# A change to a kernel

A Trainium2 kernel in Tile. Each change is traced through the code before it is run; then its result is given, and at the end why.

## The inputs

From the reference program:

~~~python
D_MODEL = 1024
BATCH = 1
SEQ = 256
DEPTH = 2
N_A_LAYERS = DEPTH // 2
N_B_LAYERS = DEPTH - N_A_LAYERS
ALPHA = (2.0 * DEPTH) ** 0.25
BETA = (8.0 * DEPTH) ** -0.25
LN_EPS = 1e-5
ROPE_THETA = 10000.0
NEG = -1e30
RET_HEADS = 4
RET_DK = D_MODEL // RET_HEADS
RET_DV = 2 * RET_DK
RET_CHUNK = 128
NSA_HEADS = 16
NSA_GROUPS = 4
NSA_REP = NSA_HEADS // NSA_GROUPS
NSA_DH = D_MODEL // NSA_HEADS
KV_W = NSA_GROUPS * NSA_DH
CMP_LEN = 32
CMP_STRIDE = 16
CMP_HIDDEN = 256
SLC_BLOCK = 64
SLC_TOPK = 16
WINDOW = 512
Q_BLOCK = 128
FORCE_BONUS = 1e3
N_EXPERTS = 16
N_EXPERT_GROUPS = 4
EXPERTS_PER_GROUP = N_EXPERTS // N_EXPERT_GROUPS
TOP_K = 2
D_EXPERT = 512
kernel_name = 'hybrid_retnet_nsa_moe'
~~~

The reference program's inputs, by name, type and shape:

~~~text
x: float32 [1, 256, 1024]
ret_w_in: float32 [1, 1024, 6144]
ret_w_out: float32 [1, 2048, 1024]
nsa_w_kv: float32 [1024, 1536]
cmp_pe_k: float32 [32, 64]
cmp_pe_v: float32 [32, 64]
cmp_k_w1: float32 [2048, 256]
cmp_k_w2: float32 [256, 64]
cmp_v_w1: float32 [2048, 256]
cmp_v_w2: float32 [256, 64]
nsa_w_in: float32 [1, 1024, 1072]
nsa_w_out: float32 [1, 1024, 1024]
router_w: float32 [1024, 16]
router_b: float32 [16]
moe_w_gate: float32 [2, 16, 1024, 512]
moe_w_up: float32 [2, 16, 1024, 512]
moe_w_down: float32 [2, 16, 512, 1024]
ln_mix_g: float32 [2, 1024]
ln_mix_b: float32 [2, 1024]
ln_ffn_g: float32 [2, 1024]
ln_ffn_b: float32 [2, 1024]
~~~

## The kernel

This version passes the check below. Parts that the changes do not touch are left out, as marked.

~~~python
from contextlib import ExitStack
import numpy as np
import concourse.bass as bass
import concourse.tile as tile
from concourse import mybir
from concourse.bass import ds
F32 = mybir.dt.float32
F32R = mybir.dt.float32r
BF16 = mybir.dt.bfloat16
I32 = mybir.dt.int32
AF = mybir.ActivationFunctionType
ALU = mybir.AluOpType
AX = mybir.AxisListType
PSUM = bass.MemoryType.PSUM
P = 128
ALPHA = float(np.float32(4.0 ** 0.25))
EPS = 1e-5
# ... lines 18 to 24 stand in the diff
N_RET, N_NSA = 32, 18
C_ID, C_TRI, C_IOTA, C_TIE, C_RANK, C_RV, C_N = 0, 128, 256, 320, 336, 352, 353
R_COS, R_SIN, R_DEC, R_N = 0, 256, 512, 512 + 4 * 384
N_CQ, N_SQ, N_CK, N_SK, N_M0, N_M1, N_M2, N_N = 0, 64, 192, 256, 384, 656, 784, 1056
W_RT, W_GT, W_K2, W_V2, W_PK, W_PV, W_LN, W_N = 0, 128, 512, 640, 768, 784, 800, 864
class Weights:
    def __init__(self, tc, ring, stage, srcs, depth, bufs):
        self.nc = tc.nc
        self.stage = stage
        self.srcs, self.bufs = srcs, bufs
        self.free = []
        self.lend(ring, depth, len(srcs))
        self.home = {}
# ... lines 38 to 56 stand in the diff
            self.pending[self.loaded] = {0, 1}
            self.loaded += 1
    def done(self, g):
        self.pending[g // 2].discard(g % 2)
        self.pump()
    def ahead(self, n=99, eng=None):
        while n and self.next < 2 * len(self.srcs) and self.next // 2 < self.loaded:
            g = self.next
            c, half = divmod(g, 2)
            r = self.raw[c][:, half * 1024:(half + 1) * 1024]
            if self.srcs[c][1][half]:
                self.parts[g] = (r, None)
# ... lines 69 to 76 stand in the diff
                self.staged += 1
                self.done(g)
                n -= 1
            self.next += 1
    def drop(self):
        g, plain = self.held.pop(0)
        if plain:
            self.done(g)
        else:
            self.staged -= 1
    def take(self, k):
        self.ahead()
        hi, lo = self.parts.pop(self.used)
        self.held.append((self.used, lo is None))
        self.used += 1
        v = lambda t: t.rearrange("p (k n) -> p k n", k=k)
        return v(hi), None if lo is None else v(lo)
    def get(self, k):
        while self.held:
            self.drop()
        return self.take(k)
def moe_order():
    o = []
    for e in range(NE + 1):
        if e < NE:
            o += [(e, j) for j in range(4)]
        if e > 0:
            o += [(e - 1, 4), (e - 1, 5)]
    return o
class Trunk:
    def __init__(self, ctx, tc, t, dbg=None):
        self.ctx, self.tc, self.nc, self.t = ctx, tc, tc.nc, t
        self.dbg = dbg or {}
        pool = lambda name, bufs, **k: ctx.enter_context(tc.tile_pool(name=name, bufs=bufs, **k))
# ... lines 111 to 120 stand in the diff
    def dump(self, name, ap):
        if name in self.dbg:
            self.nc.sync.dma_start(self.dbg[name], ap)
    def phase(self, name, **k):
        return self.tc.tile_pool(name=name, bufs=1, reuse_waits="tile", **k)
    def sums(self, pool, name):
        return [[pool.tile([P, 512], F32, tag=f"y{tb}{nh}", name=f"{name}_{tb}{nh}") for nh in range(2)] for tb in range(2)]
    def more_chunks(self, side, l):
        self.extra = self.tc.alloc_tile_pool(name=f"extra{l}", bufs=1, side=side, reuse_waits="tile")
        self.W.lend(self.extra, EXTRA, N_RET + 96 if l == 0 else len(self.W.srcs))
        self.W.pump()
    def right(self, name):
        return self.tc.alloc_tile_pool(name=name, bufs=1, side="right", reuse_waits="tile")
    def bank(self):
        self.nrot += 1
        pool = self.more if self.more is not None and self.nrot % 2 else self.rot
        return pool.tile([P, 512], F32, tag="b", name=f"bank{self.nrot}")
    def hilo(self, hi, lo, src):
        self.nc.scalar.copy(hi, src)
        self.nc.vector.tensor_sub(lo, src, hi.bitcast(F32))
    def setup(self, x):
# ... lines 142 to 147 left out
        self.rb = pp.tile([P, NE], F32, name="rb")
        self.W.pump()
        nc.gpsimd.dma_start(wsm, t["w_small"])
        nc.gpsimd.dma_start(self.rb, t["router_b"][None, :].to_broadcast([P, NE]))
        self.ident = cst[:, C_ID:C_ID + P]
# ... lines 153 to 155 left out
        nc.vector.tensor_copy(self.idb, self.ident)
# ... lines 157 to 159 left out
        self.two = pp.tile([P, 64], F32, name="two")
        nc.vector.tensor_add(self.two, self.ident[:, 0:64], self.ident[:, 64:128])
        nc.scalar.mul(self.ai, self.ident, ALPHA)
# ... lines 163 to 165 left out
    def rsqrt(self, pool, v, name):
        nc = self.nc
        n = v.shape[1]
        new = lambda c: pool.tile([P, n], F32, tag=f"rs_{c}{n}", name=f"{name}_{c}", bufs=2)
        a, d, y, q = new("a"), new("d"), new("y"), new("q")
        nc.vector.tensor_scalar_add(a, v, EPS)
        nc.vector.tensor_scalar(d, v, EPS, -0.5, op0=ALU.add, op1=ALU.mult)
        nc.vector.tensor_scalar(q.bitcast(I32), a.bitcast(I32), 1, None, op0=ALU.logical_shift_right)
        nc.vector.tensor_scalar(y.bitcast(I32), q.bitcast(I32), -1, 0x5F3759DF, op0=ALU.mult, op1=ALU.add)
        for _ in range(3):
            if n == 1:
                nc.vector.scalar_tensor_tensor(q, y, y, d, op0=ALU.mult, op1=ALU.mult)
# ... lines 178 to 180 left out
            nc.vector.scalar_tensor_tensor(y, q, 1.5, y, op0=ALU.add, op1=ALU.mult)
        return y
    def stats(self, pool, blocks, name):
        nc = self.nc
        n, m = len(blocks), len(blocks[0])
        st = pool.tile([P, n, m, 6], F32, tag=f"bn{n}{m}", name=f"{name}_st", bufs=2)
        mv = pool.tile([P, n, 2], F32, tag=f"bnmv{n}", name=f"{name}_mv", bufs=2)
        for i, parts in enumerate(blocks):
            for j, p in enumerate(parts):
                nc.vector.bn_stats(st[:, i, j, :], p)
            nc.vector.bn_aggr(mv[:, i, :], st[:, i])
        return mv, self.rsqrt(pool, mv[:, :, 1], name)
    def transpose_rows(self, src, dst):
        for j in range(0, 8, 2):
            b = self.bank()
            for jj in range(2):
                for tb in range(2):
                    self.nc.tensor.transpose(b[:, jj * 256 + tb * P:jj * 256 + tb * P + P],
                                             src[:, tb, (j + jj) * P:(j + jj + 1) * P], self.ident)
            dst(j, b.rearrange("p (a b) -> p a b", a=2))
    def proj_T(self, xh, xl):
        b = self.bank().rearrange("p (a b) -> p a b", a=2)
        for half in range(2):
            wh, wl = self.W.get(4)
            for kk in range(4):
                k = 4 * half + kk
                for m in range(2):
                    c = slice(m * P, m * P + P)
                    for i, (w, x) in enumerate(((wh, xh), (wh, xl), (wl, xh))):
                        self.nc.tensor.matmul(b[:, m, :], w[:, kk, c], x[:, k, :],
                                              start=(k == 0 and i == 0 and m == 0), stop=(k == 7 and i == 2 and m == 1))
        return b
    def proj(self, xh, xl):
        b = [self.bank(), self.bank()]
        for q in range(4):
            wh, wl = self.W.get(2)
            for kk in range(2):
                k = 2 * q + kk
                for tb in range(2):
                    c = slice(tb * P, tb * P + P)
                    for i, (x, w) in enumerate(((xh, wh), (xl, wh), (xh, wl))):
                        self.nc.tensor.matmul(b[tb], x[:, k, c], w[:, kk, :],
# ... lines 223 to 225 left out
        for tb in range(2):
            for nh in range(2):
                self.nc.tensor.matmul(y[tb][nh], self.ai, x[:, tb, nh * 512:nh * 512 + 512], start=True, stop=False)
    def out_step(self, x, w, y, tb, nh, last=False):
        c, n = slice(tb * P, tb * P + P), slice(nh * 512, nh * 512 + 512)
        for i, (a, b) in enumerate(((0, 0), (1, 0), (0, 1))):
            self.nc.tensor.matmul(y[tb][nh], x[a][:, c], w[b][:, 0, n], start=False, stop=last and i == 2)
    def proj_out(self, xh, xl, y):
        w = self.W.get(1)
        for tb in range(2):
            for nh in range(2):
                self.out_step((xh, xl), w, y, tb, nh)
    def out_tail(self, rows, y):
        while self.W.held:
            self.W.drop()
        ws = []
        def step(tb, nh):
            if not ws:
                ws.extend(self.W.take(1) for _ in rows)
            for i, (x, w) in enumerate(zip(rows, ws)):
                self.out_step(x, w, y, tb, nh, i == len(rows) - 1)
                if tb and nh:
                    self.W.drop()
        return step
    def retention(self, y):
# ... lines 251 to 256 left out
        with self.phase("x") as xp:
# ... lines 258 to 260 left out
            self.transpose_rows(x, lambda j, b: self.hilo(xh[:, j:j + 2, :], xl[:, j:j + 2, :], b))
# ... lines 262 to 273 left out
        def out_T(h, o, sg):
            for pr in range(2):
                b = self.bank().rearrange("p (a b) -> p a b", a=2)
                for d in range(2):
                    for tb in range(2):
                        nc.tensor.transpose(b[:, d, tb * P:tb * P + P],
                                            o[:, tb, (2 * pr + d) * P:(2 * pr + d + 1) * P], self.ident)
                gt = keep.tile([P, 2, 256], F32, tag="gt", name=f"gt{h}{pr}", bufs=1)
                nc.vector.tensor_mul(gt, b, sg[pr])
                self.hilo(gh[:, 2 * pr:2 * pr + 2, :], gl[:, 2 * pr:2 * pr + 2, :], gt)
        def gated(pool, h):
            return [pool.tile([P, 4, 256], F32R, tag=f"g{c}", name=f"g{c}{h}") for c in "hl"]
        prev = None
        for h in range(4):
            q = rope(self.proj_T(xh, xl), f"q{h}")
            if prev is not None:
                gh, gl = gated(keep, h - 1)
# ... lines 291 to 298 left out
            for tb in range(2):
                self.hilo(vh[:, tb, :], vl[:, tb, :], vb[tb])
            if h == 1:
                self.router(pool, 0)
            sb = self.bank()
# ... lines 304 to 312 left out
            self.hilo(smh, sml, sm)
            sg = []
            for pr in range(2):
                gbk = self.proj_T(xh, xl)
                s = keep.tile([P, 2, 256], F32, tag="sg", name=f"sg{h}{pr}", bufs=3)
                nc.scalar.activation(s, gbk, AF.Silu)
                sg.append(s)
            o = keep.tile([P, 2, 512], F32, tag="o", name=f"o{h}")
            obs = []
            for tb in range(2):
                ob = self.bank()
# ... lines 324 to 329 left out
                obs.append(ob)
# ... lines 331 to 336 left out
            for tb, ob in enumerate(obs):
                nc.vector.tensor_scalar(o[:, tb, :], ob, mv[:, tb, 0:1], rs[:, tb:tb + 1], op0=ALU.subtract, op1=ALU.mult)
# ... lines 339 to 342 left out
        gh, gl = gated(out, 3)
# ... lines 344 to 347 left out
    def router(self, pool, l):
        nc, pp = self.nc, self.pp
        wr = self.wsm[:, W_RT:W_RT + 128].rearrange("p (k e) -> p k e", k=8)
        g, b = [self.wsm[:, W_LN + 32 * l + o:W_LN + 32 * l + o + 8].unsqueeze(2).to_broadcast([P, 8, NE]) for o in (0, 8)]
        self.wp = pp.tile([P, 8, NE], F32, tag="wp", name=f"wp{l}")
        self.rsum = pp.tile([P, 2, NE], F32, tag="rsum", name=f"rsum{l}")
        wb = pool.tile([P, 8, NE], F32, name=f"wb{l}")
        su = pool.tile([P, 2, NE], F32, name=f"su{l}")
# ... lines 356 to 361 left out
        b = self.bank()
        nc.tensor.matmul(b[:, 0:2 * NE], one, su.rearrange("p a b -> p (a b)"), start=True, stop=True)
        nc.scalar.copy(self.rsum.rearrange("p a b -> p (a b)"), b[:, 0:2 * NE])
    def mix_norm(self, keep, pool, y, tail, hh, hl, l, acc):
# ... lines 366 to 368 left out
        st = pool.tile([P, 2, 2, 6], F32, name=f"mst{l}")
        mv = pool.tile([P, 2, 2], F32, name=f"mmv{l}")
        ex = pool.tile([P, 2, NE], F32, name=f"ex{l}")
# ... lines 372 to 374 left out
        def bn(tb, nh):
            nc.scalar.copy(half(r, tb, nh), y[tb][nh])
            nc.vector.bn_stats(st[:, tb, nh, :], y[tb][nh])
        def turn(tb, nh):
            b = self.bank()
            for k in range(4):
                nc.tensor.transpose(b[:, k * P:k * P + P], half(r, tb, nh)[:, k * P:k * P + P], self.ident)
            nc.scalar.copy(rT[tb][nh], b.rearrange("p (k t) -> p k t", k=4))
        def logits(tb, nh):
            if nh == 0:
                lg[tb] = self.bank()
            for k in range(4 * nh, 4 * nh + 4):
                nc.tensor.matmul(lg[tb][:, 0:NE], rT[tb][nh][:, k - 4 * nh, :], self.wp[:, k, :], start=(k == 0), stop=(k == 7))
        def dev(tb):
            rs[tb] = self.rsqrt(pool, mv[:, tb, 1:2], f"mx{l}{tb}")
        def minus(tb):
            nc.vector.scalar_tensor_tensor(ex[:, tb, :], self.rsum[:, 0], mv[:, tb, 0:1], lg[tb][:, 0:NE],
                                           op0=ALU.mult, op1=ALU.subtract)
            nc.vector.scalar_tensor_tensor(ex[:, tb, :], ex[:, tb, :], rs[tb], self.rsum[:, 1], op0=ALU.mult, op1=ALU.subtract)
        def norm(tb):
            def scale():
                nc.vector.scalar_tensor_tensor(r[tb], r[tb], mv[:, tb, 0:1], self.gb[:, 0, :],
                                               op0=ALU.subtract, op1=ALU.mult)
            def shift():
                nc.vector.scalar_tensor_tensor(h[tb], r[tb], rs[tb], self.gb[:, 1, :], op0=ALU.mult, op1=ALU.add)
            return scale, shift
        def low(tb):
            (nc.gpsimd if POOL and not tb else nc.vector).tensor_sub(hl[tb], h[tb], hh[tb].bitcast(F32))
        def dummy(f):
            nc.scalar.activation(st[0:1, 0, 0, 0:1], self.ident[0:1, 0:1], f)
# ... lines 405 to 409 left out
        nc.vector.bn_aggr(mv[:, 0, :], st[:, 0])
        dev(0)
        tail(1, 0)
        turn(0, 0)
        turn(0, 1)
# ... lines 415 to 422 left out
        self.W.ahead(POOL1, nc.gpsimd)
        nc.scalar.copy(hh[0], h[0])
        turn(1, 0)
        turn(1, 1)
# ... lines 427 to 431 left out
        nc.vector.bn_aggr(mv[:, 1, :], st[:, 1])
        norms[1][0]()
        low(0)
        self.W.ahead(POOL2, nc.gpsimd)
# ... lines 436 to 440 left out
        dummy(AF.Silu)
        norms[1][1]()
        nc.scalar.copy(hh[1], h[1])
        alpha(1)
        oh, rest = self.route(keep, pool, ex, l)
# ... lines 446 to 449 left out
        return y, oh, rest
    def route(self, keep, pool, ex, l):
        nc, cst = self.nc, self.cst
        aff = keep.tile([P, 2, NE], F32, name=f"aff{l}")
# ... lines 454 to 457 left out
        s = pool.tile([P, 2, NE], F32, name=f"s{l}")
        nc.vector.tensor_tensor(s, aff, self.rb[:, None, :].to_broadcast([P, 2, NE]), op=ALU.add)
        tie = cst[:, C_TIE:C_TIE + 16].rearrange("p (i j) -> p i j", i=4)
        def rank(v, n, name):
# ... lines 462 to 464 left out
            nc.vector.scalar_tensor_tensor(a, a, 2.0 ** 64, tie[:, None, :, :].to_broadcast([P, n, 4, 4]),
                                           op0=ALU.mult, op1=ALU.is_gt)
# ... lines 467 to 471 left out
        nc.vector.scalar_tensor_tensor(top, r1, 2.0, s8, op0=ALU.is_lt, op1=ALU.mult)
# ... lines 473 to 477 left out
        ch = keep.tile([P, 2, NE], BF16, name=f"ch{l}")
        nc.vector.scalar_tensor_tensor(ch.rearrange("p t (g i) -> p (t g) i", g=4), r2.unsqueeze(2).to_broadcast([P, 8, 4]), 1.0, sel,
                                       op0=ALU.is_lt, op1=ALU.mult)
        pb = self.bank()
        nc.tensor.matmul(pb[:, 0:NE], self.trib, ch[:, 0, :], start=True, stop=True)
        nc.tensor.matmul(pb[:, NE:2 * NE], self.oneb, ch[:, 0, :], start=True, stop=False)
        nc.tensor.matmul(pb[:, NE:2 * NE], self.trib, ch[:, 1, :], start=False, stop=True)
        pos = self.pos = keep.tile([P, 2, NE], F32, name=f"pos{l}")
        nc.vector.scalar_tensor_tensor(flat(pos), pb[:, 0:2 * NE], 1.0, flat(ch), op0=ALU.add, op1=ALU.mult)
        def weights():
            cb = self.bank()
            nc.tensor.matmul(cb[:, 0:NE], self.oneb, ch[:, 0, :], start=True, stop=False)
            nc.tensor.matmul(cb[:, 0:NE], self.oneb, ch[:, 1, :], start=False, stop=True)
            cnt = keep.tile([P, 1], F32, name=f"cnt{l}")
            nc.vector.tensor_reduce(cnt, cb[:, 0:NE], axis=AX.X, op=ALU.max)
            self.cnt = keep.tile([P, 1], I32, name=f"cnti{l}")
            nc.vector.tensor_copy(self.cnt, cnt)
            w = self.w = keep.tile([P, 2, NE], F32, name=f"w{l}")
            nc.vector.tensor_mul(w, aff, ch)
            ws = keep.tile([P, 2], F32, name=f"ws{l}")
            nc.vector.tensor_reduce(ws, w, axis=AX.X, op=ALU.add)
            nc.vector.reciprocal(ws, ws)
            nc.vector.tensor_tensor(w, w, ws.unsqueeze(2).to_broadcast([P, 2, NE]), op=ALU.mult)
        return self.one_hot(keep, 0, l), weights
    def one_hot(self, pool, g, l):
        o = pool.tile([P, 2, 4, 64], F32R, tag="oh", name=f"oh{l}_{g}", bufs=1)
        for tb in range(2):
# ... lines 505 to 508 left out
    def experts(self, pool, keep, oh0, rest, hh, hl, y, l):
        nc = self.nc
        iota = self.cst[:, C_IOTA:C_IOTA + 64]
        oh, oT, xT, ws = {0: oh0}, {}, {}, {}
        def gather_step(g, j, b, ps):
            for i, (hx, tb) in ps:
                for jj in range(2):
# ... lines 516 to 524 stand in the diff
                return [lambda j=j: gather_step(g, j, bank(), ps) for j in range(0, 8, 2)]
# ... lines 526 to 543 stand in the diff
            for i in range(2):
                for tb in range(2):
                    pair = oh[g][:, tb, 2 * i:2 * i + 2, :].bitcast(F32).rearrange("p e s -> p (e s)")
                    nc.tensor.transpose(b[:, (2 * i + tb) * P:(2 * i + tb + 1) * P], pair, self.ident)
# ... lines 548 to 628 stand in the diff
                                            pe[:, 0, :].unsqueeze(2).to_broadcast([P, 2, 64]), op=ALU.is_equal)
                    b = self.bank()
                    for j in range(8):
                        n = 0
                        for tb in range(2):
                            for hx in (hh, hl):
                                nc.tensor.matmul(b[:, j * 64:j * 64 + 64], hx[tb][:, j * P:j * P + P], o[:, tb],
                                                 start=(n == 0), stop=(n == 3))
                                n += 1
# ... lines 638 to 711 stand in the diff
            hh, hl = [[pool.tile([P, 1024], F32R, name=f"h{c}{l}{tb}") for tb in range(2)] for c in "hl"]
            with self.phase(f"route{l}") as rp:
                y, oh, rest = self.mix_norm(pool, rp, y, self.out_tail(rows, y), hh, hl, l, acc)
            keep.release()
            with self.phase(f"exp{l}") as ep:
                self.experts(ep, pool, oh, rest, hh, hl, y, l)
                if l == 1:
# ... lines 719 to 721 left out
    def norm_rows(self, pool, y, name):
# ... lines 723 to 725 left out
        nc.vector.scalar_tensor_tensor(mr, mv[:, :, 0], -1.0, rs, op0=ALU.mult, op1=ALU.mult)
        n = pool.tile([P, 2, 1024], F32, tag="xT", name=f"{name}_n", bufs=2)
        for nh in range(2):
            c = slice(nh * 512, nh * 512 + 512)
            nc.scalar.activation(n[:, 0, c], y[0][nh], AF.Identity, bias=mr[:, 0:1], scale=rs[:, 0:1])
            nc.vector.tensor_scalar(n[:, 1, c], y[1][nh], mv[:, 1, 0:1], rs[:, 1:2], op0=ALU.subtract, op1=ALU.mult)
# ... lines 732 to 735 left out
    def next_rows(self, pool, y, res, hTh, hTl):
# ... lines 737 to 740 left out
        for j in range(0, 8, 2):
            b = self.bank().rearrange("p (a b) -> p a b", a=2)
            t = pool.tile([P, 2, 256], F32, tag="nt", name=f"nt{j}", bufs=2)
            for jj in range(2):
                for tb in range(2):
                    nc.tensor.transpose(b[:, jj, tb * P:tb * P + P], n[:, tb, (j + jj) * P:(j + jj + 1) * P], self.ident)
                nc.scalar.activation(t[:, jj], b[:, jj], AF.Identity, bias=self.wsm[:, o + 8 + j + jj:o + 9 + j + jj],
                                     scale=self.wsm[:, o + j + jj:o + 1 + j + jj])
            nc.vector.tensor_copy(hTh[:, j:j + 2, :], t)
            nc.vector.tensor_sub(hTl[:, j:j + 2, :], t, hTh[:, j:j + 2, :].bitcast(F32))
        for tb in range(2):
# ... lines 752 to 756 left out
        for tb in range(2):
# ... lines 758 to 761 left out
    def nsa(self, pool, norm, keep_hT):
# ... lines 763 to 771 left out
        def rope(b, q, tb, n, out, pr):
# ... lines 773 to 777 left out
            nc.vector.tensor_tensor(t1[:, 0:n].rearrange("p h a d -> p (h a) d"),
                                    b.rearrange("p h (a d) -> p (h a) d", a=2),
                                    cos[:, None, :].to_broadcast([P, 2 * n, 32]), op=ALU.mult)
            for a in range(2):
                nc.vector.tensor_tensor(t2[:, 0:n, a], bv[:, :, 1 - a],
                                        sin[:, None, a * 32:a * 32 + 32].to_broadcast([P, n, 32]), op=ALU.mult)
# ... lines 784 to 786 left out
        with self.tc.tile_pool(name="more", bufs=4, space=PSUM, reuse_waits="tile") as self.more:
            with self.phase("nkv") as pr:
# ... lines 789 to 794 left out
                for half in range(2):
# ... lines 796 to 802 left out
                    for tb in range(2):
# ... lines 804 to 806 left out
                        self.hilo(qs[:, :, 0, :], qs[:, :, 1, :], q)
                        def turn(half=half, tb=tb, qs=qs):
                            for hh in range(2):
                                b = self.bank()
                                for i in range(4):
                                    nc.tensor.transpose(b[:, i * P:i * P + P],
                                                        qs[:, 4 * hh + i].rearrange("p a b -> p (a b)").bitcast(F32), self.ident)
                                (nc.scalar.copy if hh else nc.vector.tensor_copy)(
                                    QT[half][:, 4 * hh:4 * hh + 4, tb * P:tb * P + P],
                                    b.rearrange("p (h t) -> p h t", h=4))
                        turns.append(turn)
# ... lines 818 to 827 left out
    def shared_kv(self, pool, pr, rope, hTh, hTl, KH, KL, VS, gates):
# ... lines 829 to 834 left out
        for tb in range(2):
# ... lines 836 to 839 left out
            nc.scalar.copy(kv2[1][:, tb], bv[:, 1].unsqueeze(2).to_broadcast([P, 4, 2, 64]))
        def turn_cmp():
            for a in range(2):
                for gp in range(2):
                    b = self.bank()
                    for gg in range(2):
                        for tb in range(2):
                            nc.tensor.transpose(b[:, gg * 256 + tb * P:gg * 256 + tb * P + P],
                                                flat(kv2[a][:, tb, 2 * gp + gg]), self.ident)
                    bv = b.rearrange("p (g t) -> p g t", g=2)
                    nc.vector.tensor_copy(KC[0:64, a, 2 * gp:2 * gp + 2, :], bv[0:64])
                    nc.scalar.copy(KC[64:128, a, 2 * gp:2 * gp + 2, 0:255], bv[64:128, :, 1:256])
        def keys(br, bs):
            turns = []
            for tb in range(2):
# ... lines 855 to 860 left out
                self.hilo(kh, kl, kb)
                nc.scalar.copy(VS[:, br, tb], bv[:, 1])
                def turn(tb=tb, kh=kh, kl=kl):
                    col = ((128, 0), (272, 400))[br][tb]
                    for src, dst, eng in ((kh, KH, nc.scalar.copy), (kl, KL, nc.vector.tensor_copy)):
                        b = self.bank()
                        for g in range(4):
                            nc.tensor.transpose(b[:, g * P:g * P + P], flat(src[:, g]).bitcast(F32), self.ident)
                        eng(dst[:, :, col:col + P], b.rearrange("p (g t) -> p g t", g=4))
                turns.append(turn)
            return turns
        def blocks(a):
# ... lines 873 to 882 left out
            self.hilo(bst[:, :, 0, 0:60], bst[:, :, 1, 0:60], bf)
            return bst
        def hidden(a, bst):
            b = self.bank()
            for q in range(4):
                wh, wl = self.W.get(4)
                for kk in range(4):
                    j = 4 * q + kk
                    nc.tensor.matmul(b[:, 0:256], flat(bst[:, j]), wh[:, kk, :], start=(j == 0), stop=False)
                    nc.tensor.matmul(b[:, 0:256], flat(bst[:, j]), wl[:, kk, :], start=False, stop=(j == 15))
            c = pr.tile([64, 256], F32, tag="cf", name=f"cf{a}", bufs=2)
            nc.scalar.copy(c, b[64:128, 0:256])
            nc.vector.tensor_add(c, b[0:64, 0:256], c)
            return c
# ... lines 897 to 905 left out
        ck = hidden(0, bst)
# ... lines 907 to 912 left out
        self.hilo(wgh, wgl, wg.rearrange("p (k n) -> p k n", k=8))
        gb = self.bank()
# ... lines 915 to 918 left out
        nc.scalar.activation(ge, gb[0:48, 0:256], AF.Exp, scale=-1.0)
        cv = hidden(1, bst)
        def small(VC):
            b = self.bank()
            for tb in range(2):
                nc.tensor.transpose(b[:, tb * 48:tb * 48 + 48], ge[:, tb * P:tb * P + P], self.ident[0:48, 0:48])
# ... lines 925 to 928 left out
            b = self.bank()
            for a, c in enumerate((ck, cv)):
                nc.scalar.activation(c, c, AF.Gelu_apprx_tanh)
                for m in range(2):
                    nc.tensor.transpose(b[:, a * 128 + m * 64:a * 128 + m * 64 + 64], c[:, m * P:m * P + P], self.ident[0:64, 0:64])
# ... lines 934 to 940 left out
            b = self.bank()
# ... lines 942 to 946 left out
            for o in (0, 64):
                nc.scalar.copy(KH[o:o + 64, :, 256:271], bv)
            for o in (0, 64):
                nc.vector.tensor_sub(KL[o:o + 64, :, 256:271], bv, KH[0:64, :, 256:271].bitcast(F32))
            b = self.bank()
            for m in range(2):
                nc.tensor.matmul(b[:, 0:64], hv[:, m].rearrange("p g n -> p (g n)"), w2[1][:, m, :], start=(m == 0), stop=(m == 1))
            for g in range(4):
                nc.scalar.copy(VC[:, g, :], b[32 * g:32 * g + 16, 0:64])
        return small
    def attention(self, ap, rot2, QT, KH, KL, VS, VC, gates, mk, oTh, oTl):
        nc = self.nc
        class Unit:
# ... lines 960 to 975 left out
            def scores(u, r):
                lhs = QT[u.g // 2][:, 4 * (u.g % 2) + r, u.qb * P:u.qb * P + P]
                runs = [(0, 0, 256, 272, 128), (256, 256, 272, 400, 272)] if u.qb else [(0, 128, 272, 0, 272)]
                for off, kc, kn, mc, ml in runs:
                    b = self.bank()
# ... lines 981 to 983 left out
                    for k, (lo, hi) in u.cols.items():
                        if off <= lo < off + kn:
                            u.s[r, k] = v = b[:, lo - off:hi - off]
                            nc.vector.tensor_reduce(u.mn[:, r, k:k + 1], v, axis=AX.X, op=ALU.min)
            def exps(u, r):
                for k, (lo, hi) in u.cols.items():
                    nc.scalar.activation(u.pt[:, r, lo:hi], u.s.pop((r, k)), AF.Exp, bias=u.mn[:, r, k:k + 1],
                                         scale=-1.0, accum_out=u.sm[:, r, k:k + 1])
            def weigh(u):
# ... lines 993 to 995 left out
                if u.qb == 0:
                    nc.vector.tensor_scalar(u.cf[:, :, 0], u.cf[:, :, 0], self.cst[:, C_RV:C_RV + 1], None, op0=ALU.mult)
            def scale(u, r):
                for k, (lo, hi) in u.cols.items():
                    nc.vector.tensor_scalar(u.pt[:, r, lo:hi], u.pt[:, r, lo:hi], u.cf[:, r, k:k + 1], None, op0=ALU.mult)
            def turn(u, t):
                c, v = u.tiles[t]
                kn = v.shape[0]
                b = rot2.tile([P, 512], F32, tag="t", name=f"tb{u.i}_{t}")
                for r in range(4):
                    slot = (r % 2) * 2 + r // 2
                    nc.tensor.transpose(b[0:kn, slot * P:slot * P + P], u.pt[:, r, c:c + kn], self.ident)
                u.pT[t] = ap.tile([P, 512], F32, tag="pT", name=f"pT{u.i}_{t}", bufs=3)
                (nc.vector.tensor_copy if t == 0 else nc.scalar.copy)(u.pT[t][0:kn], b[0:kn])
            def values(u, t):
# ... lines 1011 to 1017 left out
                if t == len(u.tiles) - 1:
                    o = u.ob[:, 0:256].rearrange("p (a t) -> p a t", a=2)
                    qc = slice(u.qb * P, u.qb * P + P)
                    self.hilo(oTh[:, 2 * u.g:2 * u.g + 2, qc], oTl[:, 2 * u.g:2 * u.g + 2, qc], o)
        us = {}
        for t in range(-2, 8):
# ... lines 1024 to 1027 left out
            if t >= 0:
                u = us[t]
                n = len(u.tiles)
                a = [lambda t=t, u=u: u.turn(t) for t in range(n)]
                b = [lambda t=t, u=u: u.values(t) for t in range(n)]
                back = a[:2] + [x for p in zip(b, a[2:]) for x in p] + b[-2:]
            for r in range(4):
# ... lines 1035 to 1042 left out
                if 0 <= t + 1 < 8:
                    us[t + 1].scale(r)
# ... lines 1045 to 1048 left out
    def run(self):
# ... lines 1050 to 1057 left out
        hTh, hTl = [keep.tile([P, 8, 256], F32R, name=f"hT{c}") for c in "hl"]
# ... lines 1059 to 1078 left out
def _tables():
# ... lines 1080 to 1085 left out
    cst[:, C_TIE:C_TIE + 16] = np.where(np.arange(4)[None, :] < np.arange(4)[:, None], -2.0 ** -90, 0).reshape(-1)
# ... lines 1087 to 1102 left out
    for tb in range(2):
        ct, st = c[tb * P:tb * P + P], s[tb * P:tb * P + P]
        nsa[:, N_CK + 32 * tb:N_CK + 32 * tb + 32] = ct
        nsa[:, N_SK + 64 * tb:N_SK + 64 * tb + 64] = np.concatenate([-st, st], 1)
# ... lines 1107 to 1114 left out
def _layout(v):
    rows = lambda w: np.ascontiguousarray(w.reshape(-1, P, w.shape[1]).transpose(1, 0, 2)).reshape(P, -1)
# ... lines 1117 to 1130 left out
        d += wide(wkv[:, 512 * i:512 * i + 512])
    for w in (v["cmp_k_w1"], v["cmp_v_w1"]):
        d += [rows(w[:1024]), rows(w[1024:])]
    for i in range(2):
        d += wide(nin[:, 512 * i:512 * i + 512])
    for i in range(4):
        d += [rows(nout[256 * i:256 * i + 256])]
# ... lines 1138 to 1145 stand in the diff
                           + [v[f"ln_{n}_{c}"][l].reshape(8, P).T for l in range(2) for n in ("mix", "ffn") for c in "gb"], 1)
    ln = np.stack([np.stack([v[f"ln_{k}_g"][l], v[f"ln_{k}_b"][l]]) for l in range(2) for k in ("mix", "ffn")])
    return {"x": v["x"], "w_dense": np.stack(d), "w_moe": wm, "w_small": small, "router_b": v["router_b"], "ln_rows": ln}
def kernel(**inputs):
    import concourse.bacc as bacc
    from concourse.bass_utils import run_bass_kernel_spmd
    ins = _layout({k: np.asarray(a) for k, a in inputs.items()})
    ins.update(_tables())
# ... lines 1154 to 1164 left out
~~~

## The check

Each version is built for the chip and then run in the instruction-level simulator with its race detector on. The run must end, and the outputs must be finite and agree with the reference within bounds. A version can fail by a data race, a semaphore race, a deadlock, NaN or inf, wrong values, a read of memory that it has not written, or a refusal by the build. The simulator fills memory that was never written with NaN and refuses most reads of bytes that still belong to an earlier tile. Tile gives a tile its slot at its first write; tiles of one tag take their slots in the order in which the code first writes them, while other ready work may be reordered; a deadlock over slots is found when the kernel is built.

## Change 1, to the kernel above

~~~diff
--- before.py
+++ after.py
@@ -18,7 +18,6 @@
 NEG = 1e30
 NE = 16
 DEPTH, EXTRA, BUFS, TAIL = 7, 5, 4, 4
-PLAIN = ((3, 5), (3, 5))
 POOL = 1
 POOL1, POOL2 = 2, 2
 NCMP = 15
@@ -38,19 +37,22 @@
         self.loaded = self.freed = self.next = self.used = self.staged = 0
         self.raw, self.parts, self.pending = {}, {}, {}
         self.held = []
-    def lend(self, pool, n, end):
-        self.free += [(pool, n, end)] * n
+    def lend(self, pool, n, end, tag="raw"):
+        self.free += [(pool, n, end, tag)] * n
     def pump(self):
         while self.freed in self.pending and not self.pending[self.freed]:
             del self.pending[self.freed], self.raw[self.freed]
-            self.free.append(self.home.pop(self.freed))
+            place = self.home.pop(self.freed)
+            self.staged -= place[0] is self.stage
+            self.free.append(place)
             self.freed += 1
         while self.loaded < len(self.srcs):
             place = next((f for f in self.free if self.loaded < f[2]), None)
-            if place is None:
+            if place is None or place[0] is self.stage and self.staged == self.bufs:
                 break
             self.free.remove(place)
-            t = place[0].tile([P, 2048], F32, tag="raw", name=f"raw{self.loaded}", bufs=place[1])
+            self.staged += place[0] is self.stage
+            t = place[0].tile([P, 2048], F32, tag=place[3], name=f"raw{self.loaded}", bufs=place[1])
             self.nc.sync.dma_start(t, self.srcs[self.loaded][0])
             self.home[self.loaded] = place
             self.raw[self.loaded] = t
@@ -69,8 +71,8 @@
             elif self.staged == self.bufs:
                 return
             else:
-                hi = self.stage.tile([P, 1024], F32R, tag="whi", name=f"whi{g}")
-                lo = self.stage.tile([P, 1024], F32R, tag="wlo", name=f"wlo{g}")
+                t = self.stage.tile([P, 2, 1024], F32R, tag="st", name=f"st{g}", bufs=self.bufs)
+                hi, lo = t[:, 0], t[:, 1]
                 self.nc.scalar.copy(hi, r)
                 (eng or self.nc.vector).tensor_sub(lo, r, hi.bitcast(F32))
                 self.parts[g] = (hi, lo)
@@ -111,10 +113,10 @@
         self.pp = pool("persist", 1)
         wd, wm = t["w_dense"], t["w_moe"]
         dense = lambda a, b: [(wd[i], (False, False)) for i in range(a, b)]
-        moe = lambda l: [(wm[l, e, j], (False, j in PLAIN[e % len(PLAIN)])) for e, j in moe_order()]
+        moe = lambda l: [(wm[l, e, j], (True, True)) for e, j in moe_order()]
         srcs = dense(0, N_RET) + moe(0) + dense(N_RET, N_RET + N_NSA) + moe(1)
         depth, bufs = DEPTH, BUFS
-        self.W = Weights(tc, pool("ring", 1), pool("stage", bufs), srcs, depth, bufs)
+        self.W = Weights(tc, pool("ring", 1), pool("stage", 1), srcs, depth, bufs)
         self.rot = pool("rot", 4, space=PSUM)
         self.more = None
         self.nrot = 0
@@ -516,9 +518,9 @@
                     c = slice((j + jj) * P, (j + jj) * P + P)
                     nc.tensor.matmul(b[:, jj], hx[tb][:, c], oh[g][:, tb], start=(i == 0 and jj == 0), stop=(i == 3 and jj == 1))
             if ps[-1][0] == 3:
-                self.hilo(xT[g][:, :, j:j + 2, 0, :], xT[g][:, :, j:j + 2, 1, :], b.rearrange("p a e s -> p e a s"))
+                (nc.vector.tensor_copy if j % 4 else nc.scalar.copy)(xT[g][:, :, j:j + 2, :], b.rearrange("p a e s -> p e a s"))
         def gather(g):
-            xT[g] = pool.tile([P, 4, 8, 2, 64], F32R, tag="xT", name=f"xT{l}_{g}", bufs=2)
+            xT[g] = pool.tile([P, 4, 8, 64], F32, tag="xT", name=f"xT{l}_{g}", bufs=2)
             ps = list(enumerate(((hh, 0), (hl, 0), (hh, 1), (hl, 1))))
             bank = lambda: self.bank().rearrange("p (a e s) -> p a e s", a=2, e=4)
             if g:
@@ -526,18 +528,16 @@
             bs = [bank() for _ in range(4)]
             for j, b in enumerate(bs):
                 gather_step(g, 2 * j, b, ps[:3])
-            self.W.ahead(1)
             for j, b in enumerate(bs):
                 gather_step(g, 2 * j, b, ps[3:])
         def weigh(g):
             b = self.bank()
             for i in range(4):
                 for tb in range(2):
-                    nc.tensor.matmul(b[0:64, i:i + 1], oh[g][:, tb, i, :].bitcast(F32),
+                    nc.tensor.matmul(b[64:128, i:i + 1], oh[g][:, tb, i, :].bitcast(F32),
                                      self.w[:, tb, 4 * g + i:4 * g + i + 1], start=(tb == 0), stop=(tb == 1))
             ws[g] = pool.tile([P, 4], F32, tag="wsl", name=f"wsl{l}_{g}", bufs=2)
-            for o in (0, 64):
-                nc.vector.tensor_copy(ws[g][o:o + 64], b[0:64, 0:4])
+            nc.vector.tensor_copy(ws[g][64:128], b[64:128, 0:4])
         def turn_hot(g):
             oT[g] = pool.tile([P, 2, 2, 2, P], F32R, tag="oT", name=f"oT{l}_{g}", bufs=1)
             b = self.bank()
@@ -548,81 +548,64 @@
             for r in range(2):
                 for o in (0, 64):
                     nc.scalar.copy(oT[g][o:o + 64, r], b[64 * r:64 * r + 64].rearrange("p (i t s) -> p i t s", i=2, t=2))
-        def product(x, b, q, n, fill=()):
-            wh, wl = self.W.get(2)
+        def both(x, w, b, first, last):
+            for i in range(2):
+                nc.tensor.matmul(b[64 * i:64 * i + 64, :], x, w[:, i, :], start=first, stop=last)
+        def gate_up(e, fill=()):
+            b = self.bank()
             fill = list(fill)
-            for kk in range(2):
-                k = 2 * q + kk
-                xk = x(k)
-                if wl is None:
-                    nc.tensor.matmul(b, xk.bitcast(F32), wh[:, kk, :], start=(k == 0), stop=(k == 2 * n - 1))
-                else:
-                    nc.tensor.matmul(b, xk, wh[:, kk, :], start=(k == 0), stop=False)
-                    nc.tensor.matmul(b, xk, wl[:, kk, :], start=False, stop=(k == 2 * n - 1))
+            for k in range(8):
+                both(xT[e // 4][:, e % 4, k, :], self.W.get(2)[0], b, k == 0, k == 7)
                 if fill:
                     fill.pop(0)()
-            for f in fill:
-                f()
-        def up_proj(e, tag, fill=()):
-            x = xT[e // 4][:, e % 4]
-            b = self.bank()
-            fill = list(fill)
-            for q in range(4):
-                product(lambda k: x[:, k].rearrange("p a b -> p (a b)"), b, q, 4, fill[2 * q:2 * q + 2])
-            c = pool.tile([P, 512], F32, tag=tag, name=f"{tag}{l}_{e}", bufs=1)
-            nc.scalar.copy(c, b)
-            return c
-        def fold(c):
+            return b
+        def gated(b, w, t):
+            nc.scalar.activation(t[64:128], b[0:64], AF.Silu)
+            nc.vector.scalar_tensor_tensor(t[0:64], b[64:128], w, t[64:128], op0=ALU.mult, op1=ALU.mult)
+        def hidden(e, b):
+            t = pool.tile([P, 512], F32, tag="sh", name=f"sh{l}_{e}", bufs=1)
+            gated(b, ws[e // 4][64:128, e % 4:e % 4 + 1], t)
+            return t
+        def turn(t, hT):
             b = self.bank()
             for k in range(4):
-                nc.tensor.matmul(b[:, k * 64:k * 64 + 64], c[:, k * P:k * P + P], self.two, start=True, stop=True)
-            return b[:, 0:256]
-        def gated(e, c):
-            s = pool.tile([P, 256], F32, tag="sT", name=f"sT{l}_{e}", bufs=1)
-            nc.scalar.activation(s, fold(c), AF.Silu)
-            return s
-        def turn(e, c, s):
-            p = pool.tile([P, 256], F32, tag="hp", name=f"hp{l}_{e}", bufs=1)
-            nc.vector.tensor_mul(p, fold(c), s)
-            hT = pool.tile([P, 4, 2, 64], F32R, tag="hT", name=f"hT{l}_{e}", bufs=1)
-            pv = p.rearrange("p (k s) -> p k s", k=4)
-            self.hilo(hT[:, :, 0, :], hT[:, :, 1, :], pv)
-            return hT
+                nc.tensor.transpose(b[:, k * 64:k * 64 + 64], t[0:64, k * P:k * P + P], self.ident[0:64, 0:64])
+            nc.scalar.copy(hT, b[:, 0:256].rearrange("p (k s) -> p k s", k=4))
         def down(e, hT):
-            dh = pool.tile([P, 2, 512], F32R, tag="dh", name=f"dh{l}_{e}", bufs=1)
-            dl = pool.tile([P, 2, 512], F32R, tag="dl", name=f"dl{l}_{e}", bufs=1)
-            w = ws[e // 4][:, e % 4:e % 4 + 1]
-            for nh in range(2):
-                b = self.bank()
-                for q in range(2):
-                    product(lambda k: hT[:, k].rearrange("p a b -> p (a b)"), b, q, 2)
-                nc.scalar.activation(dh[:, nh, :], b, AF.Identity, scale=w)
-                nc.vector.scalar_tensor_tensor(dl[:, nh, :], b, w, dh[:, nh, :].bitcast(F32), op0=ALU.mult, op1=ALU.subtract)
-            return dh, dl
-        def scatter(e, dh, dl, last):
+            b = self.bank()
+            for k in range(4):
+                both(hT[:, k, :], self.W.get(2)[0], b, k == 0, k == 3)
+            d = []
+            for i in range(2):
+                t = pool.tile([P, 512], F32R, tag=f"d{i}", name=f"d{i}{l}_{e}", bufs=1)
+                hi, lo = t[64 * i:64 * i + 64], t[64 - 64 * i:128 - 64 * i]
+                self.hilo(hi, lo, b[64 * i:64 * i + 64, :])
+                d.append(t)
+            return d
+        def scatter(e, d, last):
             o = oT[e // 4][:, e % 2, e % 4 // 2]
-            def step(tb, nh, d):
-                nc.tensor.matmul(y[tb][nh], o[:, tb, :], d[:, nh, :], start=False, stop=last and d is dl)
-            return [lambda a=(tb, nh, d): step(*a) for nh in range(2) for tb in range(2) for d in (dh, dl)]
+            return [lambda tb=tb, nh=nh: nc.tensor.matmul(y[tb][nh], o[:, tb, :], d[nh], start=False, stop=last)
+                    for tb in range(2) for nh in range(2)]
         def overflow():
-            raw = pool.tile([P, 2, 2048], F32, tag="xT", name=f"o_raw{l}", bufs=2)
-            xt = pool.tile([P, 8, 64], F32, tag="cu", name=f"o_xt{l}", bufs=1)
-            d = pool.tile([64, 2, 512], F32, tag="dl", name=f"o_d{l}", bufs=1)
-            hT = pool.tile([P, 4, 64], F32, tag="sT", name=f"o_hT{l}", bufs=1)
-            ot = pool.tile([64, 2, P], F32, tag="hp", name=f"o_oT{l}", bufs=1)
-            hs = pool.tile([64, 2, 512], F32, tag="dh", name=f"o_hs{l}", bufs=1)
-            h, s = hs[:, 0], hs[:, 1]
+            work = pool.tile([P, 2048], F32, tag="xT", name=f"o_work{l}", bufs=2)
+            w = work[:, 0:1024].rearrange("p (i n) -> p i n", i=2)
+            xt = work[:, 1024:1536].rearrange("p (j s) -> p j s", j=8)
+            hT = work[:, 1536:1792].rearrange("p (k s) -> p k s", k=4)
+            ot = work[0:64, 1792:2048].rearrange("p (a t) -> p a t", a=2)
+            d = [pool.tile([P, 512], F32, tag=f"d{i}", name=f"o_d{i}{l}", bufs=1) for i in range(2)]
             o = pool.tile([P, 2, 64], F32R, tag="od", name=f"o_oh{l}", bufs=1)
             pe = pool.tile([P, 2, 2], F32, name=f"o_pe{l}")
-            wsl = pool.tile([64, 1], F32, name=f"o_ws{l}")
+            wsl = pool.tile([P, 1], F32, name=f"o_ws{l}")
             most = nc.values_load(self.cnt[0:1, 0:1], min_val=0, max_val=2 * P)
             with self.tc.If(most > 64), self.tc.For_i(0, NE, 1) as e:
                 nc.vector.tensor_copy(pe[:, 0, :], self.pos[:, :, ds(e, 1)])
                 nc.vector.tensor_copy(pe[:, 1, :], self.w[:, :, ds(e, 1)])
-                def load(i):
-                    for j in range(2):
-                        nc.gpsimd.dma_start(raw[:, j], self.t["w_moe"][l, ds(e, 1), 2 * i + j])
-                    return raw.rearrange("p j (k n) -> p (j k) n", n=512)
+                def products(x, n, first):
+                    b = self.bank()
+                    for k in range(n):
+                        nc.gpsimd.dma_start(work[:, 0:1024], self.t["w_moe"][l, ds(e, 1), first + k // 2, :, k % 2 * 1024:k % 2 * 1024 + 1024])
+                        both(x[:, k, :], w, b, k == 0, k == n - 1)
+                    return b
                 for win in range(1, 4):
                     nc.vector.tensor_scalar_add(pe[:, 0, :], pe[:, 0, :], -64.0)
                     nc.vector.tensor_tensor(o, iota[:, None, :].to_broadcast([P, 2, 64]),
@@ -638,74 +621,52 @@
                     nc.vector.tensor_copy(xt, b.rearrange("p (j s) -> p j s", j=8))
                     b = self.bank()
                     for tb in range(2):
-                        nc.tensor.matmul(b[0:64, 0:1], o[:, tb].bitcast(F32), pe[:, 1, tb:tb + 1], start=(tb == 0), stop=(tb == 1))
-                    nc.vector.tensor_copy(wsl, b[0:64, 0:1])
-                    for i in range(2):
-                        w = load(i)
-                        b = self.bank()
-                        for k in range(8):
-                            nc.tensor.matmul(b[0:64, :], xt[:, k, :], w[:, k, :], start=(k == 0), stop=(k == 7))
-                        if i == 0:
-                            nc.scalar.activation(s, b[0:64, :], AF.Silu)
-                        else:
-                            nc.vector.scalar_tensor_tensor(h, b[0:64, :], wsl, s, op0=ALU.mult, op1=ALU.mult)
-                    b = self.bank()
-                    for k in range(4):
-                        nc.tensor.transpose(b[:, k * 64:k * 64 + 64], h[:, k * P:k * P + P], self.ident[0:64, 0:64])
-                    nc.vector.tensor_copy(hT, b[:, 0:256].rearrange("p (k s) -> p k s", k=4))
+                        nc.tensor.matmul(b[64:128, 0:1], o[:, tb].bitcast(F32), pe[:, 1, tb:tb + 1], start=(tb == 0), stop=(tb == 1))
+                    nc.vector.tensor_copy(wsl[64:128], b[64:128, 0:1])
+                    gated(products(xt, 8, 0), wsl[64:128], d[0])
+                    turn(d[0], hT)
                     b = self.bank()
                     for tb in range(2):
                         nc.tensor.transpose(b[0:64, tb * P:tb * P + P], o[:, tb].bitcast(F32), self.ident)
                     nc.vector.tensor_copy(ot, b[0:64, 0:256].rearrange("p (a t) -> p a t", a=2))
-                    w = load(2)
+                    b = products(hT, 4, 4)
                     for nh in range(2):
-                        b = self.bank()
-                        for k in range(4):
-                            nc.tensor.matmul(b[0:64, :], hT[:, k, :], w[:, 4 * nh + k, :], start=(k == 0), stop=(k == 3))
-                        nc.vector.tensor_copy(d[:, nh, :], b[0:64, :])
+                        nc.vector.tensor_copy(d[nh][0:64], b[64 * nh:64 * nh + 64, :])
                         for tb in range(2):
-                            nc.tensor.matmul(y[tb][nh], ot[:, tb, :], d[:, nh, :], start=False, stop=False)
+                            nc.tensor.matmul(y[tb][nh], ot[:, tb, :], d[nh][0:64], start=False, stop=False)
         gather(0)
-        self.W.ahead(2)
         rest()
-        c = up_proj(0, "cg")
+        b = gate_up(0)
         weigh(0)
         turn_hot(0)
-        u = up_proj(0, "cu")
-        s = gated(0, c)
-        pend = late = None
+        t = hidden(0, b)
+        d = late = None
         todo = []
-        def some():
-            if todo:
-                todo.pop(0)()
         for e in range(NE):
             g = e // 4 + 1
             if e % 4 == 1 and g < 4:
                 oh[g] = self.one_hot(keep, g, l)
                 todo += gather(g) + [lambda g=g: weigh(g)]
-            fill = scatter(e - 1, *pend, False) if e else []
+            hT = pool.tile([P, 4, 64], F32, tag="hT", name=f"hT{l}_{e}", bufs=1)
+            fill = (scatter(e - 1, d, False) if e else []) + [lambda: turn(t, hT)]
             if e + 1 < NE:
-                c = up_proj(e + 1, "cg", fill)
+                b = gate_up(e + 1, fill + todo[:3])
+                todo = todo[3:]
             else:
                 for f in fill:
                     f()
-            hT = turn(e, u, s)
             if e % 4 == 0 and e:
                 turn_hot(e // 4)
+            if e + 1 < NE:
+                t = hidden(e + 1, b)
             if e == 4:
                 overflow()
-            some()
-            if e + 1 < NE:
-                u = up_proj(e + 1, "cu")
-                s = gated(e + 1, c)
-            some()
-            pend = down(e, hT)
-            some()
+            d = down(e, hT)
             if l == 1 and e > 11 and self.W.loaded == len(self.W.srcs) and not late:
                 late = pool.tile([P, 2, 1024], F32, tag="xT", name="gb3", bufs=2)
                 nc.sync.dma_start(late, self.t["ln_rows"][3:4].to_broadcast([P, 2, 1024]))
         self.gb = late
-        for f in scatter(NE - 1, *pend, True):
+        for f in scatter(NE - 1, d, True):
             f()
     def ffn(self, y, rows, keep, acc, l):
         with self.phase(f"ffn{l}") as pool:
@@ -1138,8 +1099,8 @@
     assert len(d) == N_RET + N_NSA
     wm = np.empty((2, NE, 6, P, 2048), np.float32)
     for i, n in enumerate(("moe_w_gate", "moe_w_up")):
-        wm[:, :, 2 * i:2 * i + 2] = v[n].reshape(2, NE, 2, 4, P, 512).transpose(0, 1, 2, 4, 3, 5).reshape(2, NE, 2, P, 2048)
-    wm[:, :, 4:6] = v["moe_w_down"].reshape(2, NE, 4, P, 2, 512).transpose(0, 1, 4, 3, 2, 5).reshape(2, NE, 2, P, 2048)
+        wm[:, :, 0:4].reshape(2, NE, 4, P, 2, 2, 512)[:, :, :, :, :, i] = v[n].reshape(2, NE, 4, 2, P, 512).transpose(0, 1, 2, 4, 3, 5)
+    wm[:, :, 4:6] = v["moe_w_down"].reshape(2, NE, 2, 2, P, 1024).transpose(0, 1, 2, 4, 3, 5).reshape(2, NE, 2, P, 2048)
     pe = lambda w: np.ascontiguousarray(w.reshape(16, 2 * 64).T)
     small = np.concatenate([rows(v["router_w"]), rows(nin[:, 1024:]), rows(v["cmp_k_w2"]), rows(v["cmp_v_w2"]),
                             pe(v["cmp_pe_k"]), pe(v["cmp_pe_v"])]
~~~

### Trace

1. Hunks in order.
   - `PLAIN` is removed.
   - `lend`/`pump` carry a tag and count places whose pool is `self.stage`.
   - `ahead` makes one `st` tile [P,2,1024] with `bufs=self.bufs` instead of `whi`/`wlo`.
   - Every MoE half becomes plain, and the stage pool default drops to 1.
   - `xT` becomes F32 [P,4,8,64], evacuated by ACT or DVE alternately.
   - `weigh` writes PSUM partitions 64-127.
   - `product`, `up_proj` and `fold` give way to `both`, `gate_up`, `gated`, `hidden`, `turn`, `down`, `scatter` (tags `sh`, `hT`, `d0`, `d1`).
   - `overflow` uses one `work` tile of tag `xT`.
   - The expert loop is reordered.
   - `_layout` interleaves gate with up and re-cuts down.

2. Weights bookkeeping. Does `staged -= place[0] is self.stage` corrupt the count? The printed `lend` calls are `self.lend(ring, depth, len(srcs))` and `self.W.lend(self.extra, ...)`. Neither passes the stage pool, so the term is False each time. The four-tuples match `f[2]`, `place[1]` and `place[3]`. `PLAIN` has no printed reader left.

3. The `st` tile. `hi, lo = t[:, 0], t[:, 1]` are [P,1024] views; ACT writes `hi`, and DVE writes `lo` from `r` and `hi`. `take` rearranges each view as before. Four slots of 8192 bytes equal the old 4 x (4096+4096). `bufs` is given at the tile call, so the pool default of 1 does not bind. `staged == self.bufs` limits live stages to 4, and `drop` lowers the count before a new tile is taken.

4. Plain halves. `self.parts[g] = (r, None)` leads `held.append((used, True))`, and the next `get` calls `done(g)`, which frees the raw chunk once both halves are gone. The matmuls reading the half are already emitted, so Tile orders the refill DMA behind them. `take` always finds its part: `ahead` passes plain halves with no limit while `next // 2 < loaded`, and seven ring places keep chunks loaded.

5. Chunk order. `moe_order` gives (0,0..3), (1,0..3), (0,4), (0,5), and so on. Consumption is `gate_up(0)` with 8 halves = 4 chunks; then for e=0 `gate_up(1)` with 8 halves and `down(0)` with 4 halves = 2 chunks. At e=15 there is no `gate_up`, and `down(15)` takes (15,4), (15,5). It agrees.

6. Layout. Does the assignment through `wm[:, :, 0:4].reshape(2, NE, 4, P, 2, 2, 512)[:, :, :, :, :, i]` reach `wm`? The slice is not contiguous, but the reshape only splits the last, contiguous axis of 2048, so numpy returns a view and the write lands. The target with `i` on axis 5 is (2,NE,4,P,2,512). The source `reshape(2,NE,4,2,P,512).transpose(0,1,2,4,3,5)` has that shape. Half h of chunk c holds rows (2c+h)*128+p, gate then up. `xT[..., k, :]` has model rows 128k+p, so k=2c+h matches. Down: 512 = 2*2*128 rows, each half a row block of 1024 outputs, i selecting columns 512i. `hT` block k holds hidden rows 128k+p. It agrees.

7. `both`. `nc.tensor.matmul(b[64 * i:64 * i + 64, :], x, w[:, i, :], start=first, stop=last)`: K=128, M=64, N=512, F32 by F32, one 2 KiB bank. The column start 64 is among the allowed 0/32/64/96. Do the two interleaved groups clear each other's bits? The Trainium skill's page "PSUM — Partial Sum Buffer" says a first matmul clears only the quadrants it writes, and groups in different quadrants of one bank are independent. i=0 covers quadrants 0-1, i=1 quadrants 2-3. In `gate_up` each half starts at k=0 and accumulates to k=7. Sound.

8. `weigh`. Output `b[64:128, i:i+1]`, closed over tb=0,1 before the next i; a later start clears bits but not finished data. The copy fills `ws[g][64:128]`; rows 0-63 stay unwritten. The only reader, `ws[e // 4][64:128, e % 4:e % 4 + 1]`, stays in the written rows.

9. `gated`. ACT writes `t[64:128]` from `b[0:64]` (gate). DVE computes `t[0:64] = b[64:128] * w * t[64:128]`. One PSUM tensor input; the SBUF tensor and the pointer scalar both start at 64, so the quadrant warning for two SBUF inputs does not apply. Row 64+s of `b` is up for slot s, and `ws` row 64+s is its weight. The weight is applied before a linear down product, so moving it there keeps the result.

10. `turn` and `down`. The transposes take `t[0:64, ...]` with a 64x64 identity into [128,64] regions, all F32. `down` splits `b[0:64]` into `d0` hi rows 0-63 and lo rows 64-127; for i=1, hi is rows 64-127 and lo rows 0-63. In each subtraction source and `hi` start at the same partition. Every row of both F32R tiles is written. `turn_hot` copies the one-hot to both `o in (0, 64)`, so the K=128 scatter sums hi and lo whichever half holds which.

11. Late closures. `lambda: turn(t, hT)` reads loop variables when called. It is called inside `gate_up(e + 1, ...)`, before `t = hidden(e + 1, b)`, or in the direct loop at e=15. So it sees expert e. Slots with one buffer: `t(e+1)` is written after `turn(e)` reads; `hT(e+1)` after `down(e)`; `d(e)` after `scatter(e-1)`. No cycle arises.

12. Are all fills run? `gate_up` pops one per k, at most 8. At e=1: 4 scatters + turn + 3 todo = 8. At e=2: 5 + the remaining 2 = 7. `xT[1]` and `ws[1]` are therefore complete before `gate_up(4)` and `hidden(4)` in trip e=3. The same holds for e=5,6 and e=9,10.

13. PSUM slots: `b` stays live while fills take banks from the four `rot` slots. At e=1 the order is b(2), turn, gather j=0, 2, 4. A fifth bank could need b(2)'s slot. That fifth fill is index 7, popped after the matmuls of k=7, and the turn's bank can be freed by the copy into `hT` before it. No wait closes a circle here, as Tile allocates slots from a free pool. At e=2: b(3), turn, gather j=6, weigh, four in all. In the prologue b, weigh and turn_hot take three.

14. `oh`/`oT`, one buffer each. `turn_hot(1)` at e=4 comes after `scatter(3)` in `gate_up(5)`; `oh[2]` is made at e=5 after it. At e=8 and e=9 it repeats. Ordered.

15. `overflow`. `work` takes 2048*4 = 8192 bytes, equal to `xT` (4*8*64*4) and to `gb3`. Columns 0-1023 weights, 1024-1535 xt, 1536-1791 hT, 1792-2047 ot: disjoint. At e=4 `xT[0]` has had its last reader, `gate_up(3)`, and `d(3)` has been scattered. Chunks run `first + k // 2` = 0..3 and 4..5, each half in range. `gated` writes `d[0]`, `turn` reads it, and only then is `d[0][0:64]` overwritten. If the block is skipped, nothing reads its tiles.

16. `gather_step`: source and target are both [P,4,2,64]; j=0,4 go to ACT, j=2,6 to DVE, all of `xT` written. Space falls: `xT` from 2*16 KiB to 2*8 KiB, and `cg`, `cu`, `dh`, `dl` go away.

17. The tail: `late` needs `loaded == len(srcs)` by e=15; `down(15)` consumes the final chunk, so it has been loaded, and `self.gb` is set. `scatter(NE - 1, d, True)` sets stop on each bank's last matmul.

18. Weighing. No fault was found. The riskiest new access is the pair of column halves accumulating in one bank while fills hold other banks; independent quadrants close the value question, and the turn's freed bank closes the slot question. What remains is an unseen rule of the builder about F32 matmuls writing at partition 64, on which the Trainium skill names no ban. The forecast is a pass.

Verdict before the run: it passes the check (chance of passing: 82 in 100).

### Result

The version passed the check.

## Why change 1 passed

A near version deadlocked:

~~~text
DeadlockException: Deadlock detected!
Tile bank85_2615 (needed by I-2598, BassTileConditionalBlock from kernel.py::601) is waiting for a slot of tag 'b' of pool 'rot' (bufs=4); only 1 of that tag's slots is held (by bank82_2532), but this control-flow block can't start until as many are free as its body uses.
If the tiles on a line above must be live at the same time, raise bufs= for their tag or give some of them another tag.
  line 1123, in kernel: with tile.TileContext(nc) as tc:
~~~

From that version to this one:

~~~diff
--- before.py
+++ after.py
@@ -593,5 +593,4 @@
             hT = work[:, 1536:1792].rearrange("p (k s) -> p k s", k=4)
             ot = work[0:64, 1792:2048].rearrange("p (a t) -> p a t", a=2)
-            sh = pool.tile([P, 512], F32, tag="sh", name=f"o_sh{l}", bufs=1)
             d = [pool.tile([P, 512], F32, tag=f"d{i}", name=f"o_d{i}{l}", bufs=1) for i in range(2)]
             o = pool.tile([P, 2, 64], F32R, tag="od", name=f"o_oh{l}", bufs=1)
@@ -625,6 +624,6 @@
                         nc.tensor.matmul(b[64:128, 0:1], o[:, tb].bitcast(F32), pe[:, 1, tb:tb + 1], start=(tb == 0), stop=(tb == 1))
                     nc.vector.tensor_copy(wsl[64:128], b[64:128, 0:1])
-                    gated(products(xt, 8, 0), wsl[64:128], sh)
-                    turn(sh, hT)
+                    gated(products(xt, 8, 0), wsl[64:128], d[0])
+                    turn(d[0], hT)
                     b = self.bank()
                     for tb in range(2):
@@ -659,8 +658,8 @@
             if e % 4 == 0 and e:
                 turn_hot(e // 4)
+            if e + 1 < NE:
+                t = hidden(e + 1, b)
             if e == 4:
                 overflow()
-            if e + 1 < NE:
-                t = hidden(e + 1, b)
             d = down(e, hT)
             if l == 1 and e > 11 and self.W.loaded == len(self.W.srcs) and not late:
~~~

The weakest place is the order around `overflow()` at e=4, because a control-flow block starts only when as many `rot` slots are free as its body uses. This rule comes from the message.

The near version ran `overflow()` between `b = gate_up(e + 1, ...)` and `t = hidden(e + 1, b)`. The accumulated bank was then still unread. bank82_2532 is that bank of `gate_up(5)`: `turn(t, hT)` and `turn_hot(1)` take the next two numbers, and the block's first bank is bank85_2615. The reader that would release it, `hidden(5)`, stood after the block. It also could not be moved ahead: its `sh` tile has one slot, and `o_sh` came before it in that tag's order. So the block waited for the bank, and the bank's reader waited behind the block.

Here `t = hidden(e + 1, b)` precedes `overflow()`. `gated` reads both halves of `b`, so the bank is released. `todo` was emptied at e=2, so no printed later fill keeps another bank.

The reorder needs the other two hunks. `t` of expert 5 now holds the single `sh` slot until `turn` runs inside `gate_up(6)`, after the block. An `o_sh` inside would therefore likely wait for ever (not run). `gated(products(xt, 8, 0), wsl[64:128], d[0])` avoids that tag. The previous `d0` tile was scattered inside `gate_up(5)`, and the next is written by `down(4)` after the block.

The trace in hindsight. On slots the forecast rested on steps 11, 13 and 15, but none tested the decisive point: which banks and which `sh` tile are live when the conditional block of `overflow` starts. Step 13 counts banks at e=1, e=2 and the prologue, not at the block in e=4. Step 15 checks `xT` and `d0` there and passes over `sh`, `rot` and the place of `hidden`. The closing step therefore named a different place as riskiest. Recounts hold: 4+1+3=8 fills at e=1, 7 at e=2, 8192 bytes for `work`. The pass settles the doubt about building F32 matmuls that write at partition 64; it settles nothing about the chip.

To carry over. When a kernel has a conditional block whose body takes tiles from shared tags, list the tiles of those tags still unread at the block, and, where they leave too few slots free for the body, check that enough of their last readers stand before it and need no slot the block takes first.
